# A change to a kernel

A Trainium2 kernel in raw Bass. Each change is traced through the code before it is run; then its result is given, and at the end why.

## The inputs

From the reference program:

~~~python
D_MODEL = 1024
BATCH = 1
SEQ = 1024
DEPTH = 1
N_MIXERS = 2
N_HGRN_LAYERS = (DEPTH + N_MIXERS - 1) // N_MIXERS
N_ATTN_LAYERS = (DEPTH - 1 + N_MIXERS - 1) // N_MIXERS
HGRN_HEAD_DIM = 128
HGRN_HEADS = D_MODEL // HGRN_HEAD_DIM
HGRN_CHUNK = 64
ATTN_HEADS = 16
ATTN_HEAD_DIM = D_MODEL // ATTN_HEADS
DILATED_GROUPS = ((128, 1), (512, 4), (2048, 16))
N_GROUPS = len(DILATED_GROUPS)
ATTN_BLOCK = 128
MLP_HIDDEN = 4 * D_MODEL
NORM_EPS = 1e-6
MIX_WIDTH = D_MODEL
CONV_WIDTH = MIX_WIDTH // 2
CONV_GROUPS = 8
CONV_K = 3
RET_WIDTH = MIX_WIDTH - CONV_WIDTH
RET_HEADS = 4
RET_HEAD_DIM = RET_WIDTH // RET_HEADS
RET_CHUNK = 128
ROPE_BASE = 10000.0
D_FF = 4 * D_MODEL
IN_COLS = 3 * CONV_WIDTH + 4 * RET_WIDTH
_drawn_inputs = setup_inputs
def setup_inputs(seed=0):
    out = dict(first_inputs(seed))
    for name, value in second_inputs(seed + 1).items():
        if name != "x":
            out[name + "_2"] = value
    return out
def setup_inputs(seed=0):
    import zlib
    import numpy as np
    out = dict(_drawn_inputs(seed))
    spreads = {}
    factors = {'hgrn_out_norm': 3.254, 'ret_norm_g_2': 3.215, 'norm_mlp': 2.721, 'conv_norm_g_2': 2.883}
    for name, (base, spread) in spreads.items():
        noise = np.random.default_rng([zlib.crc32(name.encode()), seed]).standard_normal(out[name].shape)
        drawn = base * np.exp(spread * noise) if base else spread * noise
        out[name] = __import__('jax').numpy.asarray(drawn.astype(out[name].dtype))
    for name, factor in factors.items():
        out[name] = (out[name] * factor).astype(out[name].dtype)
    return out
~~~

## The kernel

This version passes the check below. Parts that the changes do not touch are left out, as marked.

~~~python
from contextlib import ExitStack
import numpy as np
import concourse.bass as bass
from concourse import mybir
ALU = mybir.AluOpType
ACT = mybir.ActivationFunctionType
F32 = mybir.dt.float32
F32R = mybir.dt.float32r
U8 = mybir.dt.uint8
P = 128
D = 1024
S = 1024
KT = D // P
HALF = 512
NH = S // HALF
BLK = 128
NB = S // BLK
# ... lines 18 to 50 left out
HG_ORDER = ("v", "L7", "L0", "k", "L1", "kv", "L2", "T", "L3", "o", "L4", "L5", "L6", "back")
HG_NEWER = ("L0", "L1", "L2", "L3", "L4", "L5", "L6")
HG_OLDER = tuple(x for x in HG_ORDER if x not in HG_NEWER)
RET_ORDER = ("v", "kv", "o", "scores", "back", "k")
# ... lines 55 to 70 left out
        first = T_HGRN if n == 1 else T_HGRN2 + len(HG_ORDER) * (n - 2)
# ... lines 72 to 74 left out
    at = RET_ORDER.index(name)
# ... lines 76 to 87 left out
    n, stride, first = step
# ... lines 89 to 94 left out
    n, stride, first = step
# ... lines 96 to 98 left out
def build(nc, stream, x_t, gains, conv_w, lower_bound, head_rows, head_scalars, rope, ident_in, ones_in, masks_in, x_park, op_park, out_t):
    with ExitStack() as ctx:
        cursor = [(nc.sbuf_base + 63) // 64 * 64]
        def place(name, shape, dtype=F32, at=None):
            size = int(np.prod(shape[1:])) * (1 if dtype == U8 else 4)
            if at is None:
                at = cursor[0]
                cursor[0] += (size + 31) // 32 * 32
            return nc.alloc_sbuf_tensor_at(name, shape, dtype, offset=at)
# ... lines 108 to 113 left out
        KB = 1024
        at_x, at_r0, at_r1 = room(32 * KB), room(88 * KB), room(64 * KB)
        x_res = place("x_res", [P, KT, S], at=at_x)
        x_in = place("x_in", [P, KT, S], at=at_x)
        hi = [place(f"operand{r}_hi", [P, KT, S], F32R, at=a) for r, a in enumerate((at_r0, at_r1))]
        lo = [place(f"operand{r}_lo", [P, KT, S], F32R, at=a + 32 * KB) for r, a in enumerate((at_r0, at_r1))]
# ... lines 120 to 126 left out
        sq_sum = place("sq_sum", [P, NH, HALF], at=at_sum)
        g_in = place("g_in", [P, NH, HALF], at=at_sum)
        conv_u = place("conv_u", [P, S + 2], at=at_sum)
        at_work = at_r0 + 64 * KB
        work = place("work", [P, 4, HALF], at=at_work)
# ... lines 132 to 135 left out
        sig = place("sig", [P, NH, HALF], at=at_sig)
        sq_sum_g = place("sq_sum_g", [P, NH, HALF], at=at_inv)
# ... lines 138 to 162 left out
        op_hi = [place(f"wino{n}_hi", [P, 2, HALF], F32R, at=at_r1 + n * 8 * KB) for n in range(7)]
        op_lo = [place(f"wino{n}_lo", [P, 2, HALF], F32R, at=at_r1 + n * 8 * KB + 4 * KB) for n in range(7)]
        op_raw = [place(f"wino{n}", [P, 2, HALF], at=at_r1 + n * 8 * KB + 4 * KB) for n in range(7)]
        stage = place("stage", [P, 4, HALF], at=at_r1 + 56 * KB)
# ... lines 167 to 173 left out
        at_xop = [at_r0 + n * KB for n in (0, 8, 32, 40, 64, 72, 80)]
        xop_hi = [place(f"xop{n}_hi", [P, 2, HALF], F32R, at=at_xop[n]) for n in range(7)]
        xop_lo = [place(f"xop{n}_lo", [P, 2, HALF], F32R, at=at_xop[n] + 4 * KB) for n in range(7)]
        xop_raw = [place(f"xop{n}", [P, 2, HALF], at=at_xop[n] + 4 * KB) for n in range(7)]
        y_hi, y_lo = [None] * 7, [None] * 7
        for op, m, half in ((B11, 4, 0), (T1, 4, 1), (B21, 6, 0), (B22, 6, 1)):
            y_hi[op] = hi[0][:, m:m + 2, half * HALF:(half + 1) * HALF]
            y_lo[op] = lo[0][:, m:m + 2, half * HALF:(half + 1) * HALF]
        swapped = [place(f"swapped{n}", [P, 2, 2, HALF], F32R, at=at_x + n * 8 * KB) for n in range(len(SWAPPED))]
        for n, op in enumerate(SWAPPED):
            y_hi[op], y_lo[op] = swapped[n][:, 0], swapped[n][:, 1]
        y_raw = [None] * 8
        for n, op in enumerate((B11, B12, B21, T1)):
            y_raw[op] = place(f"y_raw{n}", [P, 2, HALF], at=at_r1 + (32 + 4 * n) * KB)
        for n, op in enumerate(SWAPPED):
            y_raw[op] = place(f"swapped_raw{n}", [P, 2, HALF], at=at_x + n * 8 * KB + 4 * KB)
        x_sq = place("x_sq", [P, NH, HALF], at=at_xop[T4])
# ... lines 191 to 196 stand in the diff
        r_k_t = place("ret_k_t", [P, NB, P], at=a + 4 * KB)
        r_v = place("ret_v", [P, NB, P], at=a + 8 * KB)
        r_state = place("ret_state", [P, NB, P], at=a + 12 * KB)
        a = at_r1 + 32 * KB
        r_q = place("ret_q", [P, S], at=a)
        r_k = place("ret_k", [P, S], at=a + 4 * KB)
        r_cos = place("ret_cos", [P, S], at=a + 8 * KB)
        r_sin = place("ret_sin", [P, S], at=a + 12 * KB)
        r_qx = place("ret_q_xi", [P, S], at=a + 16 * KB)
        r_v_t = place("ret_v_t", [P, S], at=a + 20 * KB)
# ... lines 207 to 209 left out
        prod_ps = ctx.enter_context(nc.psum_tensor("prod_ps", [P, 4, HALF], F32))
# ... lines 211 to 221 left out
        prod = sem("prod")
# ... lines 223 to 259 left out
        sq_ready = sem("sq_ready")
        norm_sum = sem("norm_sum")
# ... lines 262 to 284 left out
        banks = [prod_ps[:, n] for n in range(4)] + [side_ps[:, 0, 0:HALF], side_ps[:, 0, HALF:S]]
# ... lines 286 to 291 left out
        def plain_h(m):
            return [plain_raw[:, m + n % 2, (n // 2) * HALF:(n // 2 + 1) * HALF] for n in range(4)]
        Y_ORDER = SWAPPED + (T1,)
        PLAIN_ORDER = [piece for m in range(0, KT, 2) for piece in ((m, 0), (m + 1, 1), (m, 1), (m + 1, 0))]
        H_ORDER = (B11, T1, T2, B21, B22, T3, T4)
        def square_home(m, half):
            if m < X_WINO:
                return x_sq[:, half]
            if m < KT - 1:
                return x_raw[:, m + 1, half * HALF:(half + 1) * HALF]
            return stage[:, 0] if half else last_sq[:]
        early_product = side_ps[:, 0, HALF:S]
# ... lines 304 to 311 left out
        def _(sp):
# ... lines 313 to 323 left out
            def load_x(half, k):
                tok = slice(half * HALF, (half + 1) * HALF)
# ... lines 326 to 342 left out
            def two(n):
                return x_res[:, 2 * n:2 * n + 2]
# ... lines 345 to 348 left out
            def mlp(u_before, u0, index):
# ... lines 350 to 353 left out
                def fetch_behind(g, r, u, n):
                    if n < 2:
                        sp.wait_ge(up_prod, at(g, 14, 7 * (first_up + r) + (3, 5)[n]))
                    else:
                        sp.wait_ge(prod, at(g, 16, 2 * (u0 + u) + 4))
# ... lines 359 to 403 left out
            for k in range(KT):
# ... lines 405 to 407 left out
                sp.dma_start(x_res[:, k], x_t[k]).then_inc(x_again[k], 16)
# ... lines 409 to 411 left out
            for half in range(NH):
                for k in range(KT):
                    tok = slice(half * HALF, (half + 1) * HALF)
                    sp.wait_ge(final_tile, half * KT + k + 1)
                    sp.dma_start(out_t[k, :, tok], x_res[:, k, tok]).then_inc(stored, 16)
            sp.wait_ge(stored, 16 * NH * KT)
        @block.gpsimd
        def _(pool):
            def split_unit(u, slot, slot_free=None):
# ... lines 421 to 423 left out
                elif not (isinstance(u, int) and u < 2):
                    pool.wait_ge(prod, u * 2 - 2)
                pool.sem_inc(high_begun, 1)
# ... lines 427 to 433 left out
            def split_after_late_start(u, slot, seen):
# ... lines 435 to 441 left out
                pool.wait_ge(prod, u * 2 - 2)
# ... lines 443 to 450 left out
            def split_pair(u, slot, q):
# ... lines 452 to 464 left out
                pool.sem_inc(high_made, 1)
            def split_upper(u, r):
                pool.wait_ge(w_landed[1], u * 8 + 8)
                pool.wait_ge(prod, u * 2 - 2)
                pool.sem_inc(high_begun, 1)
# ... lines 470 to 481 left out
            def split_both(u, q):
# ... lines 483 to 499 left out
                for slot in range(2):
                    low(a22_lo[slot][:], w_raw[:, slot, 6:8], more_hi[slot][:, 4:6], 7 + slot).then_inc(w_split, 1)
                    pool.sem_inc(high_made, 1)
            def split_mlp(u0, index):
# ... lines 504 to 524 left out
                def add_gained(m):
                    pool.wait_ge(sq_ready, 32 + 4 * m + 4)
# ... lines 527 to 536 left out
                pool.sem_inc(w_split, PAIRS)
                pool.sem_inc(high_made, PAIRS)
                for slot in range(2):
                    pool.sem_inc(w_landed[slot], 16 * PAIRS // 2)
# ... lines 541 to 571 left out
        def _(pe):
# ... lines 573 to 577 left out
            def tiles(slot, half, region, ks, count=None, into=None):
                into = prod_ps[:, 2 * slot + half] if into is None else into
                act = slice(half * HALF, (half + 1) * HALF)
                for k in ks:
                    if count is not None:
                        pe.wait_ge(*count(k, half))
                    w_h, w_l = w_hi[:, slot, k], w_lo[:, slot, k]
                    a_h, a_l = hi[region][:, k, act], lo[region][:, k, act]
                    nc.tensor.matmul(into, w_h, a_h, start=(k == 0), stop=False)
                    nc.tensor.matmul(into, w_h, a_l, start=False, stop=False)
                    last = nc.tensor.matmul(into, w_l, a_h, start=False, stop=(k == KT - 1))
                return last
            def product(u, slot, half, region, count=None, mid=None):
                begin(u, slot, half)
                tiles(slot, half, region, range(KT // 2), count)
                if mid is not None:
                    mid()
                tiles(slot, half, region, range(KT // 2, KT), count).then_inc(prod, 1)
            def by_tile_then_half(ready, before):
                return lambda k, half: (ready, before + (2 * k + half + 1))
            def late_start(u, region, count, after):
                for b in range(4):
                    begin(u + b // 2, b // 2, b % 2)
                    last = tiles(b // 2, b % 2, region, range(KT - 1), count)
# ... lines 602 to 605 left out
                for b in range(4):
                    tiles(b // 2, b % 2, region, [KT - 1], count).then_inc(prod, 1)
            def units(u0, pairs, region, first=0):
                with pe.Fori(first, pairs) as j:
                    for slot in range(2):
                        for half in range(NH):
                            product(j * 2 + (u0 + slot), slot, half, region)
# ... lines 613 to 652 left out
            flat_sum = sq_sum[:].rearrange("p h t -> p (h t)")
            flat_sum_g = sq_sum_g[:].rearrange("p h t -> p (h t)")
            def norm_sums(t, count, total=flat_sum, chunks=range(NB)):
                all_taken(t)
                pe.wait_ge(norm_sum, count)
                sums(t % 2, total, chunks=chunks)
# ... lines 659 to 662 left out
            def stage_start(u, region, count, t_norm, sums_count, roots):
                product(u, 0, 0, region, count)
                norm_sums(t_norm, sums_count)
                product(u, 0, 1, region, count)
                norm_spread(t_norm + 1, roots)
                product(u + 1, 1, 0, region)
                product(u + 1, 1, 1, region)
            def hgrn_iteration(n, par, mid_start=False):
# ... lines 671 to 703 left out
                def chunk_kv():
                    if older:
                        taken_from(hgrn_step(n, "v"))
                        taken_from(hgrn_step(n, "k"))
                        blocks_128(pair_free(hgrn_step(n, "kv")), lambda c: h_k_t[:, c], lambda c: h_v[:, c], NB - 1)
# ... lines 709 to 734 left out
                for j, (uu, slot, half) in enumerate(slots):
                    if mid_start and j < 5:
                        continue
                    product(uu, slot, half, 0, mid=mids[j])
# ... lines 739 to 743 left out
            for _ in range(WARM_PRODUCTS):
                nc.tensor.matmul(prod_ps[:, 3], sig[:, 0, 0:P], sig[:, 0], start=True, stop=True)
            def tiles_as_split(u, count):
                for k in range(KT):
                    if k % 2 == 0 and k < 6:
                        pe.wait_ge(first_split[u], k // 2 + 1)
                    elif k == 6:
                        pe.wait_ge(w_split, u + 1)
                    last = tiles(u, 0, 0, [k], count)
                return last
            tiles_as_split(0, x_count).then_inc(prod, 1)
            tiles_as_split(1, None)
            tiles(0, 1, 0, range(KT), x_count).then_inc(prod, 1)
            tiles(1, 1, 0, range(KT)).then_inc(prod, 2)
            pe.wait_ge(w_split, 3)
            tiles(0, 0, 0, range(KT // 2), into=early_product)
            pe.wait_ge(tables_in, 16 * 3)
            norm_sums(T_NORM0, 1)
            tiles(0, 0, 0, range(KT // 2, KT - 1), into=early_product)
            norm_spread(T_NORM0 + 1, 1)
            tiles(0, 0, 0, [KT - 1], into=early_product).then_inc(prod, 1)
# ... lines 765 to 782 left out
            def wino(into, slot, which, operand, first):
                for kk in range(2):
                    w_h, w_l = weight(slot, which, kk)
                    a_h, a_l = operand[0][:, kk], operand[1][:, kk]
                    nc.tensor.matmul(into, w_h, a_h, start=first and kk == 0, stop=False, skip_group_check=not first)
                    nc.tensor.matmul(into, w_h, a_l, start=False, stop=False, skip_group_check=not first)
                    mm = nc.tensor.matmul(into, w_l, a_h, start=False, stop=kk == 1, skip_group_check=not first)
# ... lines 790 to 793 left out
            def end_sums(half):
                t = T_NORM4 + 2 * half
                (pair_free if half else all_taken)(t)
                pe.wait_ge(norm_sum, 6 + half)
# ... lines 798 to 804 left out
            def last_down(u, h_count, order):
                def piece(n, ks, count=None):
                    m, half = order[n]
                    act = slice(half * HALF, (half + 1) * HALF)
                    into = prod_ps[:, 2 * (m % 2) + half]
                    for k in ks:
                        if count is not None:
                            pe.wait_ge(*count(k, half))
                        at_w = 4 * (m % 2) + k
                        w_h, w_l = w_hi[:, m // 2 % 2, at_w], w_lo[:, m // 2 % 2, at_w]
                        a_h, a_l = hi[1][:, k, act], lo[1][:, k, act]
                        nc.tensor.matmul(into, w_h, a_h, start=k == 0, stop=False)
                        nc.tensor.matmul(into, w_h, a_l, start=False, stop=False)
                        mm = nc.tensor.matmul(into, w_l, a_h, start=False, stop=k == WINO - 1)
                    return mm
                def bank_of(n):
                    m, half = order[n]
                    return m % 2, half
                def whole(n):
                    m, half = order[n]
                    pe.wait_ge(w_split, u + m // 2 + 1)
                    ahead = [p for p in range(n) if bank_of(p) == bank_of(n)][-1]
                    pe.wait_ge(evac, 2 * u + ahead + 1)
                    piece(n, range(WINO)).then_inc(prod, 1)
                pe.wait_ge(w_split, u + 1)
                pe.wait_ge(evac, 2 * u - 4)
                for n in (0, 2, 3):
# ... lines 832 to 841 stand in the diff
                    for n in range(13, 16):
                        whole(n)
                    return
                end_sums(0)
                whole(13)
                end_spread(0)
                whole(14)
                whole(15)
                end_sums(1)
                end_spread(1)
            def mlp(u0, index, before, h_before, t_norm, count, roots):
# ... lines 853 to 872 left out
                def pairs(g):
                    for p in range(PAIRS):
# ... lines 875 to 905 left out
                        wino(bank_a[p % 2], slot, S3, h_op[T3], False).then_inc(prod, 2)
                def upper(into, i, half, first, start, mid=None):
                    act = slice(half * HALF, (half + 1) * HALF)
                    for kk in range(KT - X_WINO):
# ... lines 910 to 912 left out
                        if kk == 2 and mid is not None:
                            mid()
# ... lines 915 to 917 left out
                        nc.tensor.matmul(into, w_h, a_h, start=not more, stop=False, skip_group_check=not first)
                        nc.tensor.matmul(into, w_h, a_l, start=False, stop=False, skip_group_check=not first)
                        mm = nc.tensor.matmul(into, w_l, a_h, start=False, stop=kk == KT - X_WINO - 1,
# ... lines 921 to 924 left out
                def first_up_pair(u, into, after_p3, after_p7):
                    b_u, b_v, b_w, b_z = into
# ... lines 927 to 950 left out
                    wino(b_u, 0, A22, x_op[T4], False).then_inc(prod, 2)
                    upper(b_v, 0, 1, False, True).then_inc(up_prod, 1)
                    upper(b_u, 1, 0, False, True).then_inc(prod, 2)
                def up_pair(g, r, q, u, into, both_split=True, new=False, behind_down=False, fetched=False, in_last=None):
                    b_u, b_v, b_w = into[:3]
                    u += u0
                    def half(bank, slot, which, op, first, part, y_wait=None):
# ... lines 958 to 962 left out
                        if slot and y_wait is not None:
                            if new:
                                pe.wait_ge(y_ready, 4 * index + (2, 1, 3, 4)[y_wait])
                            elif fetched and y_wait:
                                pe.wait_ge(op_back[y_wait - 1], at(g, 16, 16 * (first_group + 1)))
                        return wino(bank, slot, which, (x_op, y_op)[slot][op], first and slot == 0)
                    def both(*product, y_wait=None):
                        half(bank, 0, *product)
                        return half(bank, 1, *product, y_wait=y_wait)
# ... lines 972 to 997 left out
                    half(b_u, 0, A22, T4, False, None).then_inc(prod, 2)
# ... lines 999 to 1001 left out
                    half(b_u, 1, A22, T4, False, None, 3).then_inc(prod, 2)
# ... lines 1003 to 1006 left out
                first_up_pair(u0, near_banks, lambda: norm_sums(t_norm, count), lambda: norm_spread(t_norm + 1, roots))
# ... lines 1008 to 1012 left out
                def h_count(k, half):
                    return h_ready, h_before + PLAIN_ORDER.index((k, half)) + 1
                last_down(u, h_count, LAST_ORDER if index else TILE_ORDER)
            mlp(U_MLP1, 0, 32, 0, T_NORM1, 2, HEADS1 + 2)
            def ret_old(n, name):
                pair = all_taken(ret_step(n, name))
                if name == "v":
                    pe.wait_ge(v_t_ready, n + 1)
                    turn(pair, r_v_t)
                elif name == "kv":
                    blocks_128(pair, lambda c: r_k_t[:, c], lambda c: r_v[:, c], NB - 1)
                elif name == "o":
                    pe.wait_ge(states_ready, n + (HEADS1 + 1))
                    outputs(pair, r_v, r_s, r_state, r_qx)
                else:
                    pe.wait_ge(o_normed, n + (HEADS1 + 1))
                    turn(pair, o_keep)
# ... lines 1030 to 1038 left out
            def both_sums(half):
                pe.wait_ge(norm_sum, 3 + half)
                if half:
                    pe.wait_ge(gained_added, KT)
                for n, total in enumerate((flat_sum, flat_sum_g)):
                    if half == 0:
                        pair_free(T_NORM2 + n)
                    sums((T_NORM2 + n) % 2, total, chunks=half_chunks(half), finished=half == 1)
            def both_norms():
                pe.wait_ge(rms_paired, 1)
                norm_spread(T_NORM2 + 2, HEADS1 + 3, 1)
                spread((T_NORM2 + 3) % 2)
            def ret_iteration(n, par, first=False):
                u = n * 3 + U_IN2
                s0, s1 = par, 1 - par
                def old(name):
# ... lines 1055 to 1066 stand in the diff
                product(u + 2, s0, 0, 0)
                if not first:
                    ret_new(n, "scores")
                product(u + 2, s0, 1, 0, mid=None if first else lambda: ret_old(n - 1, "back"))
                if first:
                    ret_new(n, "scores")
                ret_new(n, "k")
            ret_iteration(0, 0, True)
            ret_iteration(1, 1)
            with pe.Fori(1, HEADS2 // 2) as i:
# ... lines 1077 to 1079 left out
            product(U_G2, 0, 0, 0, mid=lambda: ret_old(last_head, "v"))
            ret_old(last_head, "kv")
            product(U_G2, 0, 1, 0)
            ret_old(last_head, "o")
            product(U_G2 + 1, 1, 0, 0)
            product(U_G2 + 1, 1, 1, 0)
            product(U_G2 + 2, 0, 0, 0)
            ret_old(last_head, "back")
            product(U_G2 + 2, 0, 1, 0)
            for half in range(NH):
                product(U_G2 + 3, 1, half, 0)
# ... lines 1091 to 1100 left out
            for j in range(CONV_TILES):
                for part in range(3):
                    u = U_CONV + 3 * j + part
                    product(u, u % 2, 0, 0)
                    if j and part == 1:
                        conv_spread(j - 1)
                    product(u, u % 2, 1, 0, mid=(lambda: conv_sums(j - 1)) if j and part == 0 else None)
# ... lines 1108 to 1113 left out
        def _(dve):
            def tokens(half):
                return slice(half * HALF, (half + 1) * HALF)
            def bank(slot, half):
                return prod_ps[:, 2 * slot + half]
            def wait_prod(u, half):
                dve.wait_ge(prod, u * 2 + (half + 1))
# ... lines 1121 to 1125 left out
            def factor(t, chunks=slice(0, NB)):
                nc.vector.tensor_scalar(one_norm[:, chunks], done_step(t)[:, chunks], 1.0 / D, EPS,
                                        ALU.mult, ALU.add).then_inc(taken(t), 1)
# ... lines 1129 to 1134 left out
            def scaled(dst, u, slot, half, product=None):
                wait_prod(u, half)
                nc.vector.tensor_tensor(dst, bank(slot, half) if product is None else product, inv_rms[:, tokens(half)], ALU.mult
                                        ).then_inc(evac, 1)
            nc.vector.memset(sig[:, 0], 0.0).then_inc(warm, 1)
            nc.vector.memset(sq_sum[:], 0.0)
            dve.wait_ge(gains_in, 16)
            def add_squares(half, slot, total, count):
                dve.wait_ge(sq_ready, count)
                return nc.vector.tensor_tensor(total[:, half], total[:, half], work[:, slot], ALU.add)
            def low_part(src, m, half, region, gain_row, count):
                dve.wait_ge(u_high, count)
                nc.vector.scalar_tensor_tensor(
                    lo[region][:, m, tokens(half)], src[:, m, tokens(half)], gain[:, gain_row, m:m + 1],
                    hi[region][:, m, tokens(half)].bitcast(F32), ALU.mult, ALU.subtract
                ).then_inc(u_ready, 1)
            def add_first(n):
# ... lines 1152 to 1155 left out
                add_squares(n // KT, n % 4, sq_sum, n + 1).then_inc(sq_added, 1)
            for k in range(KT):
                low_part(x_in, k, 0, 0, G_MIX1, k + 1)
            dve.wait_ge(params_in, 16 * 3)
            nc.vector.tensor_tensor(lb[:, 1], lb[:, 0], lb[:, 0], ALU.subtract).then_inc(lb_step, 1)
            for k in range(KT):
                low_part(x_in, k, 1, 0, G_MIX1, KT + k + 1)
# ... lines 1163 to 1172 left out
            nc.vector.tensor_scalar(lb[:, 4], lb[:, 3], -1.0, 1.0, ALU.mult, ALU.add)
# ... lines 1174 to 1176 left out
            dve.sem_inc(norm_sum, 1)
            factor(T_NORM0)
            nc.vector.tensor_copy(inv_rms[:, 0:HALF], done_step(T_NORM0 + 1)[:, 0:HALF])
            dve.drain()
            dve.wait_ge(half_spread, 1)
            dve.sem_inc(taken(T_NORM0 + 1), 1)
# ... lines 1183 to 1189 left out
            def gate_mul(o, gain_row, h, half, count):
                dve.wait_ge(g_sig, count)
                if o is ho:
                    dve.wait_ge(heads_back, h + 1)
                nc.vector.scalar_tensor_tensor(g_in[:, half], g_in[:, half], gain[:, gain_row, h:h + 1],
                                               sig[:, half], ALU.mult, ALU.mult)
# ... lines 1196 to 1198 left out
            def gate_low(h, half, count):
                dve.wait_ge(u_high, count)
# ... lines 1201 to 1203 left out
            def norm_factor(count):
                dve.wait_ge(o_squared, count)
                nc.vector.tensor_reduce(one_norm, o_sq[:].rearrange("p (c v) -> p c v", c=NB),
                                        mybir.AxisListType.X, ALU.add)
                dve.drain()
                nc.vector.tensor_scalar(one_norm, one_norm, 1.0 / P, EPS, ALU.mult, ALU.add)
# ... lines 1210 to 1216 left out
            def hgrn_iteration(n, par):
# ... lines 1218 to 1267 left out
                def second(j):
# ... lines 1269 to 1271 left out
                    elif j >= 4:
                        dve.wait_ge(q_sig, n * 2 + (j - 3))
                        q = h_q[par][:, tokens(j - 4)]
                        last = nc.vector.scalar_tensor_tensor(q, q, float(P) ** -0.5, sig[:, j - 4],
# ... lines 1276 to 1293 left out
                if older:
                    step = hgrn_step(n, "kv")
                    kv = done_step(step).rearrange("p (c v) -> p c v", c=NB)
                    nc.vector.tensor_copy(h_state[:, 1], kv[:, 0])
                    for c in range(1, NB - 1):
                        dve.drain()
                        last = nc.vector.scalar_tensor_tensor(
                            h_state[:, c + 1], h_state[:, c], h_d[LEVELS - 1][:, c:c + 1], kv[:, c],
                            ALU.mult, ALU.add)
                    last.then_inc(taken(step), 1)
                    dve.drain()
                    dve.sem_inc(states_ready, 1)
# ... lines 1306 to 1330 left out
                if project:
                    dve.wait_ge(gates, n * 2 + 2)
                    at = slice(n, n + 1) if static else bass.ds(n, 1)
                    nc.vector.tensor_scalar(h_d[0][:], h_d[0][:], lb[:, 4, at], lb[:, 3, at], ALU.mult, ALU.add)
# ... lines 1335 to 1351 left out
            hgrn_iteration(HEADS1 + 1, 1)
            def gate(u0, o, gain_row, h, half, g_before, high_before):
                gate_take(u0, h, half)
                gate_mul(o, gain_row, h, half, g_before + 2 * h + half + 1)
                gate_low(h, half, high_before + 2 * h + half + 1)
            for h in range(6, HEADS1):
                for half in range(NH):
                    gate(U_G1, ho, G_OUT1, h, half, 0, 16)
            def advance(u0, make_operand, gain_row, high_before, sq_before, with_gain=False):
                dve.drain()
# ... lines 1362 to 1379 stand in the diff
                        if half == 0 and m % 2 == 0 and m < 2 * len(SWAPPED):
                            dve.wait_ge(x_back[m // 2], 16 * PARKS[0])
                        nc.vector.tensor_tensor(x_res[:, m, tokens(half)], bank(m % 2, half),
# ... lines 1383 to 1392 stand in the diff
            def weight_sums(landed, slot_free, slot):
                dve.wait_ge(w_landed[slot], landed)
                dve.wait_ge(*slot_free)
                raw, made = w_raw[:, slot], s12[slot]
                nc.vector.tensor_tensor(made[:, 0:2], raw[:, 4:6], raw[:, 6:8], ALU.add)
                dve.drain()
                nc.vector.tensor_tensor(made[:, 2:4], made[:, 0:2], raw[:, 0:2], ALU.subtract
                                        ).then_inc(w_sum, 1)
            def more_weight_sums(slot, slot_free=None):
                raw, made = w_raw[:, slot], s34[slot]
# ... lines 1403 to 1408 left out
            def advance_to_mlp(u0, index, gain_row, high_before, sq_before, t_norm, reload=False):
                dve.drain()
                nc.vector.memset(sq_sum[:], 0.0)
                def finish(m, half):
                    n = 2 * m + half + 1
                    if m >= X_WINO:
                        low_part(x_res, m, half, 0, gain_row, high_before + n)
                    dve.wait_ge(sq_ready, sq_before + n)
                    nc.vector.tensor_tensor(sq_sum[:, half], sq_sum[:, half], square_home(m, half), ALU.add)
# ... lines 1418 to 1438 left out
                def first_weights():
                    u = u0 + KT
                    weight_sums(u * 8 + 16, (prod, 2 * u - 2), 0)
# ... lines 1442 to 1444 left out
                for m in range(KT):
                    for half in range(NH):
# ... lines 1447 to 1449 left out
                        nc.vector.tensor_tensor(x_res[:, m, tokens(half)], bank(m % 2, half),
                                                x_res[:, m, tokens(half)], ALU.add).then_inc(evac, 1)
                        if m or half:
                            finish(*divmod(2 * m + half - 1, 2))
                        if (m, half) in extra:
                            extra[m, half]()
                finish(KT - 1, 1)
                dve.drain()
                dve.sem_inc(norm_sum, 1)
# ... lines 1459 to 1461 left out
                for n, (op, other) in enumerate(((T2, T1), (T3, B12))):
                    dve.wait_ge(x_parked[n], 16 * (index * PARKS[0] + 1))
                    for kk in range(2):
                        part = nc.vector.scalar_tensor_tensor(
                            y_raw[op][:, kk], x_res[:, 6 + kk, tokens(1)], gain[:, gain_row, 6 + kk:7 + kk],
# ... lines 1467 to 1475 left out
            def mlp(u0, index, h_before, t_norm, finish):
# ... lines 1477 to 1490 left out
                def take(g, p, name, m, half, src):
# ... lines 1492 to 1494 left out
                    nc.vector.tensor_tensor(x_res[:, m, tokens(half)], src, x_res[:, m, tokens(half)],
                                            ALU.add).then_inc(down_taken, 1)
                def nothing():
                    pass
                def finish_up(g, r, u, b, h, before22=nothing, before12=nothing, before21=nothing, before11=nothing,
# ... lines 1500 to 1505 left out
                    def end_c12():
                        nc.vector.tensor_tensor(c12, b_v, c21, ALU.add)
# ... lines 1508 to 1514 left out
                    nc.vector.tensor_tensor(c12, b_w, c12, ALU.add)
# ... lines 1516 to 1520 left out
                    nc.vector.tensor_tensor(c22, b_u, c22, ALU.add).then_inc(up_taken, 1)
                    before22()
                    dve.drain()
                    if start:
                        wait_up(6)
                        nc.vector.tensor_tensor(c22, b_z, c22, ALU.add)
# ... lines 1527 to 1533 left out
                def sums(g, u, slot, free=None):
                    if free is None:
                        free = prod, at(g, 16, 2 * (u0 + u) - 2)
# ... lines 1537 to 1549 left out
                def near_phase(g):
# ... lines 1551 to 1554 left out
                    combine(T2, op_raw[T3][:], stage_b11, ALU.add)
# ... lines 1556 to 1567 left out
                def take_pairs(g):
                    for p in range(PAIRS):
# ... lines 1570 to 1587 left out
                        dve.wait_ge(prod, at(g, 16, 2 * (u0 + 6 + p) + 2))
                        nc.vector.tensor_tensor(x_res[:, m + 1, tokens(1)], a, x_res[:, m + 1, tokens(1)],
                                                ALU.add).then_inc(evac, 2)
                        if p < PAIRS - 1:
                            sums(g, 8 + p, p % 2)
                        else:
                            more_weight_sums(1, (prod, at(g, 16, 2 * (u0 + 11) - 2)))
# ... lines 1595 to 1624 left out
                def plain_lows(m, h):
                    for n, (k, half) in enumerate(PLAIN_ORDER[2 * m:2 * m + 4]):
# ... lines 1627 to 1632 left out
                dve.sem_inc(taken(t_norm + 1), 1)
                plain_lows(2, plain_h(2))
                finish(u0 + PLAIN_DOWN[index])
            mlp(U_MLP1, 0, 0, T_NORM1, lambda u: advance(u, True, G_END1_MIX2, 48, 32, with_gain=True))
            t = T_NORM2
            nc.vector.tensor_scalar(tok_rms[:, 0, :, 0], done_step(t)[:, 0:NB], 1.0 / D, EPS,
                                    ALU.mult, ALU.add).then_inc(taken(t), 1)
# ... lines 1640 to 1645 left out
            nc.vector.tensor_scalar(tok_rms[:, 1, :, 0], tok_rms[:, 1, :, 0], EPS, None, ALU.add)
# ... lines 1647 to 1658 left out
            def end_of_block1(*tiles):
                for m in tiles:
                    nc.vector.scalar_tensor_tensor(x_res[:, m], x_res[:, m], gain[:, G_END1, m:m + 1],
# ... lines 1662 to 1677 left out
            def ret_states(n):
                step = ret_step(n, "kv")
                kv = done_step(step).rearrange("p (c v) -> p c v", c=NB)
# ... lines 1681 to 1688 left out
                dve.sem_inc(states_ready, 1)
            def ret_out(n):
# ... lines 1691 to 1693 left out
                dve.sem_inc(o_kept, 1)
# ... lines 1695 to 1702 left out
            def ret_iteration(n, par, first=False):
                u, s0, s1 = n * 3 + U_IN2, par, 1 - par
# ... lines 1705 to 1720 left out
                dve.sem_inc(qk_ready, 1)
# ... lines 1722 to 1736 left out
                dve.sem_inc(v_t_ready, 1)
# ... lines 1738 to 1769 left out
            def conv_factor(j):
                t = T_CONV + 2 * j
                nc.vector.tensor_scalar(tok_rms[:, 0].rearrange("p c g -> p (c g)"),
                                        done_step(t)[:, 0:2 * NB], 1.0 / CONV_GROUP, EPS,
                                        ALU.mult, ALU.add).then_inc(taken(t), 1)
# ... lines 1775 to 1781 left out
            def conv_y(j):
# ... lines 1783 to 1786 left out
                dve.sem_inc(y_full, 2)
# ... lines 1788 to 1793 left out
            for j in range(CONV_TILES):
                u = U_CONV + 3 * j
                scaled(conv_u[:, 2:2 + HALF], u, u % 2, 0)
                if j:
                    conv_factor(j - 1)
                scaled(conv_u[:, 2 + HALF:], u, u % 2, 1)
# ... lines 1800 to 1802 left out
                for half in range(NH):
                    scaled(sig[:, half], u + 1, (u + 1) % 2, half)
                    dve.drain()
                    part = conv_u[:, 2 + half * HALF:2 + (half + 1) * HALF]
                    nc.vector.tensor_tensor(part, part, sig[:, half], ALU.mult)
# ... lines 1808 to 1811 left out
                for tap in (1, 2):
                    dve.drain()
                    nc.vector.scalar_tensor_tensor(o_keep[:], conv_u[:, tap:tap + S], cw[:, tap, j:j + 1],
                                                   o_keep[:], ALU.mult, ALU.add)
                for half in range(NH):
                    scaled(sig[:, half], u + 2, u % 2, half)
                    dve.drain()
                    nc.vector.tensor_tensor(o_keep[:, tokens(half)], o_keep[:, tokens(half)], sig[:, half],
                                            ALU.mult)
                dve.drain()
                dve.sem_inc(o_kept, 1)
# ... lines 1823 to 1826 left out
            def last_advance(u0):
                dve.drain()
                nc.vector.memset(sq_sum[:], 0.0)
                tokens_of = [slice(h * NB // 2, (h + 1) * NB // 2) for h in range(NH)]
                def take(n):
# ... lines 1832 to 1834 left out
                    dve.wait_ge(prod, 2 * u0 + n + 1)
                    nc.vector.tensor_tensor(x_res[:, m, tokens(half)], bank(m % 2, half),
                                            x_res[:, m, tokens(half)], ALU.add).then_inc(evac, 1)
                def add(n):
                    if n and LAST_ORDER[n - 1][1] == LAST_ORDER[n][1]:
                        dve.drain()
                    add_squares(LAST_ORDER[n][1], 2 * ((n + 1) % 2), sq_sum, 81 + n)
                def half_summed():
                    dve.drain()
                    dve.sem_inc(norm_sum, 1)
                def finals(half, tiles):
                    t = T_NORM4 + 2 * half + 1
                    rms = done_step(t)[:, tokens(half)]
                    for m in tiles:
                        nc.vector.scalar_tensor_tensor(
                            x_res[:, m, tokens(half)], x_res[:, m, tokens(half)], gain[:, G_FINAL, m:m + 1],
                            rms, ALU.mult, ALU.mult).then_inc(final_tile, 1)
                first_half = 2 * KT - 4
                for n in range(first_half):
                    take(n)
                    if n:
                        add(n - 1)
                add(first_half - 1)
# ... lines 1858 to 1860 left out
                add(first_half)
                take(first_half + 1)
                add(first_half + 1)
# ... lines 1864 to 1866 left out
                add(first_half + 2)
                take(first_half + 3)
                finals(0, range(3, 4))
                add(first_half + 3)
# ... lines 1871 to 1877 left out
        def _(act):
# ... lines 1879 to 1882 left out
            def tokens(half):
                return slice(half * HALF, (half + 1) * HALF)
            act.wait_ge(warm, 1)
            nc.scalar.activation(sig[:, 1, 0:8], sig[:, 0, 0:8], ACT.Square)
            act.wait_ge(gains_in, 16)
            def high_part(src, m, half, gain_row):
                nc.scalar.activation(hi[0][:, m, tokens(half)], src[:, m, tokens(half)], ACT.Copy,
                                     scale=gain[:, gain_row, m:m + 1]).then_inc(u_high, 1)
            def first_square(n):
                if n >= 4:
                    act.wait_ge(sq_added, n - 3)
                nc.scalar.activation(work[:, n % 4], x_in[:, n % KT, tokens(n // KT)], ACT.Square).then_inc(sq_ready, 1)
# ... lines 1895 to 1905 left out
            def root(count, view):
                act.wait_ge(var_ready, count)
# ... lines 1908 to 1910 left out
            nc.scalar.activation(inv_rms[:, HALF:S], side_ps[:, 1, HALF:S], ACT.Copy).then_inc(half_spread, 1)
            def sigmoid_g(u0, h, half):
                act.wait_ge(evac, 2 * (u0 + h) + half + 1)
                nc.scalar.activation(sig[:, half], g_in[:, half], ACT.Sigmoid).then_inc(g_sig, 1)
# ... lines 1915 to 1917 left out
            def squares_o(count):
                act.wait_ge(o_kept, count - HEADS1)
                nc.scalar.activation(o_sq[:], o_keep[:], ACT.Square).then_inc(o_squared, 1)
# ... lines 1921 to 1941 left out
            def take_o(n):
                step = hgrn_step(n, "o")
                o = done_step(step)
                nc.scalar.activation(o_sq[:], o, ACT.Square).then_inc(o_squared, 1)
                nc.scalar.activation(o_keep[:], o, ACT.Copy).then_inc(taken(step), 1)
            def take_back(n):
# ... lines 1948 to 1951 left out
                act.sem_inc(heads_back, 1)
            def hgrn_iteration(n, par):
# ... lines 1954 to 1959 left out
                def q_sigmoid(half):
                    act.wait_ge(evac, g + (half + 5))
                    nc.scalar.activation(sig[:, half], h_q[par][:, tokens(half)], ACT.Sigmoid
# ... lines 1963 to 2036 left out
            gate_high(10)
            gate_sigmoid(11)
            take_back(HEADS1 + 1)
            gate_high(11)
            for j in range(12, 2 * HEADS1):
                gate_sigmoid(j)
                gate_high(j)
            def advance(u0, make_operand, gain_row, with_gain=False):
                for m in range(KT):
                    for half in range(NH):
# ... lines 2047 to 2059 stand in the diff
                nc.scalar.activation(w_hi[:, slot, 0:4], w_raw[:, slot, 0:4], ACT.Copy).then_inc(w_high, 1)
            def high_s12(slot, sums_made):
                act.wait_ge(w_sum, sums_made)
                nc.scalar.activation(w_hi[:, slot, 4:8], s12[slot][:], ACT.Copy).then_inc(w_high, 1)
            def high_s34(slot, sums_made):
                act.wait_ge(w_sum, sums_made)
                nc.scalar.activation(more_hi[slot][:, 0:4], s34[slot][:], ACT.Copy).then_inc(w_high, 1)
            def high_a22(slot):
                nc.scalar.activation(more_hi[slot][:, 4:6], w_raw[:, slot, 6:8], ACT.Copy).then_inc(w_high, 1)
            def weight_highs(landed, slot_free, slot, sums_before, fourth=None):
                act.wait_ge(w_landed[slot], landed)
                act.wait_ge(prod, slot_free)
# ... lines 2072 to 2077 left out
            def advance_to_mlp(u0, index, gain_row):
# ... lines 2079 to 2083 left out
                def scale(m, half):
                    op = (B21, B22)[half] if m >= 2 else (B11, T3)[half]
                    nc.scalar.activation(xop_raw[op][:, m % 2], x_res[:, m, tokens(half)], ACT.Copy,
                                         scale=gain[:, gain_row, m:m + 1]).then_inc(x_scaled, 1)
                for m in range(KT):
                    for half in range(NH):
# ... lines 2090 to 2092 left out
                        else:
                            high_part(x_res, m, half, gain_row)
                        nc.scalar.activation(square_home(m, half), x_res[:, m, tokens(half)], ACT.Square
                                             ).then_inc(sq_ready, 1)
# ... lines 2097 to 2099 left out
                        elif (m, half) == (2, 0):
                            high_of(T1, 1)
                        elif (m, half) == (3, 1):
# ... lines 2103 to 2108 left out
                            act.sem_inc(u_high, 2 * X_WINO)
                        elif (m, half) == (6, 1):
# ... lines 2111 to 2113 left out
            def mlp(u0, index, count, finish):
# ... lines 2115 to 2124 left out
                def relu_copy(g, r, u, h, b):
                    act.wait_ge(prod, at(g, 16, 2 * (u0 + u) + 4))
# ... lines 2127 to 2130 left out
                def squares_early(g, r, h, then=None):
                    for n, at_h in enumerate((0, 3)):
                        act.wait_ge(h_made, at(g, 4, 2 * (first_up + r) + n + 1))
                        nc.scalar.activation(h[at_h], h[at_h], ACT.Square).then_inc(h_sq, 1)
                        if then is not None:
                            then(n)
                def squares_late(g, r, u, h, b, then=None, between=None, behind=None):
                    act.wait_ge(evac, at(g, 16, 2 * (u0 + u) + 2))
                    nc.scalar.activation(h[2], h[2], ACT.Square).then_inc(h_sq, 1)
# ... lines 2140 to 2147 left out
                    nc.scalar.activation(h[1], h[1], ACT.Square).then_inc(h_sq, 1)
# ... lines 2149 to 2152 left out
                def unit_free(g, u):
                    act.wait_ge(prod, at(g, 16, 2 * (u0 + u) - 2))
# ... lines 2155 to 2225 left out
                def scale_new():
                    row = (G_MLP1, G_MLP2)[index]
                    for op, m, half in ((B11, 4, 0), (B12, 4, 1), (B21, 6, 0)):
                        for kk in range(2):
                            part = nc.scalar.activation(y_raw[op][:, kk], x_res[:, m + kk, tokens(half)], ACT.Copy,
# ... lines 2231 to 2253 left out
                root(count, one_norm)
# ... lines 2255 to 2289 left out
                finish(u0 + PLAIN_DOWN[index])
            mlp(U_MLP1, 0, HEADS1 + 2, lambda u: advance(u, True, G_END1_MIX2, True))
            act.wait_ge(prod, 2 * U_IN2)
# ... lines 2293 to 2321 left out
            def last_squares(u0):
                for n, (m, half) in enumerate(LAST_ORDER):
                    act.wait_ge(evac, 2 * u0 + n + 1)
                    nc.scalar.activation(work[:, 2 * ((n + 1) % 2)], x_res[:, m, tokens(half)], ACT.Square
                                         ).then_inc(sq_ready, 1)
# ... lines 2327 to 2330 left out
    first = ("P1", "P5", "P6", "P2", "P3")
# ... lines 2332 to 2357 left out
    half = P // 2
# ... lines 2359 to 2435 left out
~~~

## The check

Each version is built for the chip and then run in the instruction-level simulator with its race detector on. The run must end, and the outputs must be finite and agree with the reference within bounds. A version can fail by a data race, a semaphore race, a deadlock, NaN or inf, wrong values, a read of memory that it has not written, or a refusal by the build. The simulator fills memory that was never written with NaN and refuses most reads of bytes that still belong to an earlier tile.

## Change 1, to the kernel above

~~~diff
--- before.py
+++ after.py
@@ -191,6 +191,11 @@
         x_raw = place("x_raw", [P, KT, S], at=at_r0 + 32 * KB)
         last_sq = place("last_sq", [P, HALF], at=at_sig + 2 * KB)
         plain_raw = place("plain_raw", [P, KT, S], at=at_r1 + 32 * KB)
+        LATE_PIECES = tuple((n, gained) for n in range(10, 2 * KT) for gained in range(2 - n % 2))
+        late_sq = place("late_sq", [P, 8, HALF], at=at_r0 + 72 * KB)
+        def late_home(n, gained):
+            i = LATE_PIECES.index((n, gained))
+            return late_sq[:, i] if i < 8 else work[:, i - 8]
         ro = place("ret_o", [P, HEADS2, S], at=at_r1)
         a = at_r1 + 16 * KB
         r_s = place("ret_scores", [P, NB, BLK], at=a)
@@ -832,10 +837,12 @@
                     piece(n, (0, 1), h_count)
                 pe.wait_ge(evac, 2 * u - 2)
                 piece(1, (0, 1), h_count)
-                for n in range(4):
+                for n in range(2):
                     piece(n, (2,), h_count)
-                for n in range(4):
+                for n in range(2):
                     piece(n, (3,), h_count).then_inc(prod, 1)
+                for n in range(2, 4):
+                    piece(n, (2, 3), h_count).then_inc(prod, 1)
                 for n in range(4, 13):
                     whole(n)
                 if order is not LAST_ORDER:
@@ -1055,12 +1062,13 @@
                     return None if first else lambda: ret_old(n - 1, name)
                 count = by_tile_then_half(u_ready, 48) if first else None
                 product(u, s0, 0, 0, count, mid=old("v"))
+                if not first:
+                    ret_old(n - 1, "kv")
+                product(u, s0, 1, 0, count)
                 if first:
                     both_sums(0)
+                    both_sums(1)
                 else:
-                    ret_old(n - 1, "kv")
-                product(u, s0, 1, 0, count, mid=(lambda: both_sums(1)) if first else None)
-                if not first:
                     ret_old(n - 1, "o")
                 product(u + 1, s1, 0, 0, mid=both_norms if first else None)
                 product(u + 1, s1, 1, 0)
@@ -1362,18 +1370,21 @@
                 nc.vector.memset(sq_sum[:], 0.0)
                 if with_gain:
                     nc.vector.memset(sq_sum_g[:], 0.0)
-                def finish(m, half, low_last=False):
+                def add_late(piece, gained):
+                    half = piece % 2
+                    dve.wait_ge(sq_ready, sq_before + 2 * piece + gained + 1)
+                    total = sq_sum_g if gained else sq_sum
+                    nc.vector.tensor_tensor(total[:, half], total[:, half], late_home(piece, gained), ALU.add)
+                def finish(m, half):
                     n = 2 * m + half + 1
-                    if make_operand and not low_last:
+                    if make_operand:
                         low_part(x_res, m, half, 0, gain_row, high_before + n)
-                    if with_gain:
+                    if not with_gain:
+                        add_squares(half, 2 * (n % 2), sq_sum, sq_before + n)
+                    elif (n - 1, 0) not in LATE_PIECES:
                         add_squares(half, 2 * (n % 2), sq_sum, sq_before + 2 * n - 1)
                         if half == 0:
                             add_squares(half, 2 * (n % 2) + 1, sq_sum_g, sq_before + 2 * n)
-                    else:
-                        add_squares(half, 2 * (n % 2), sq_sum, sq_before + n)
-                    if make_operand and low_last:
-                        low_part(x_res, m, half, 0, gain_row, high_before + n)
                 for m in range(KT):
                     for half in range(NH):
                         wait_prod(u0 + m, half)
@@ -1383,10 +1394,15 @@
                                                 x_res[:, m, tokens(half)], ALU.add).then_inc(evac, 1)
                         if m or half:
                             finish(*divmod(2 * m + half - 1, 2))
+                finish(KT - 1, 1)
                 if with_gain:
-                    dve.drain()
-                    dve.sem_inc(norm_sum, 1)
-                finish(KT - 1, 1, with_gain)
+                    for n, (piece, gained) in enumerate(LATE_PIECES):
+                        if gained == 0 and piece % 2 == 0 and n:
+                            dve.drain()
+                        if piece == 2 * KT - 1 and gained == 0:
+                            dve.drain()
+                            dve.sem_inc(norm_sum, 1)
+                        add_late(piece, gained)
                 dve.drain()
                 dve.sem_inc(norm_sum, 1)
             X_ORDER = (B11, T1, B21, B22, T2, T3, T4)
@@ -2047,13 +2063,14 @@
                         act.wait_ge(evac, 2 * (u0 + m) + half + 1)
                         if make_operand:
                             high_part(x_res, m, half, gain_row)
-                        slot = 2 * ((half + 1) % 2)
-                        nc.scalar.activation(work[:, slot], x_res[:, m, tokens(half)], ACT.Square
-                                             ).then_inc(sq_ready, 1)
+                        slot, n = 2 * ((half + 1) % 2), 2 * m + half
+                        late = with_gain and (n, 0) in LATE_PIECES
+                        nc.scalar.activation(late_home(n, 0) if late else work[:, slot], x_res[:, m, tokens(half)],
+                                             ACT.Square).then_inc(sq_ready, 1)
                         if with_gain:
                             if half and m >= 2:
                                 act.wait_ge(gained_added, m - 1)
-                            into = sig[:, m % 2] if half else work[:, slot + 1]
+                            into = sig[:, m % 2] if half else late_home(n, 1) if late else work[:, slot + 1]
                             nc.scalar.activation(into, x_res[:, m, tokens(half)], ACT.Square,
                                                  scale=gain[:, G_END1, m:m + 1]).then_inc(sq_ready, 1)
             def high_raw(slot):
~~~

### Trace

1. Hunks in order.
   - Hunk 1: adds `LATE_PIECES`, `late_sq` (`[P, 8, HALF]` F32 at `at_r0 + 72 * KB`) and `late_home`, which spills into `work`.
   - Hunk 2: PE `last_down`, order of k steps 2 and 3 over the first four pieces. PSUM banks of `prod_ps`, semaphores `h_ready` and `prod`.
   - Hunk 3: PE `ret_iteration`, `both_sums(0)` and `both_sums(1)` now both follow the two first products. `norm_sum`, `gained_added`, side PSUM.
   - Hunk 4: DVE `advance`, `add_late` and a new `finish`. `sq_sum`, `sq_sum_g`, `sq_ready`.
   - Hunk 5: DVE tail loop over `LATE_PIECES` with drains and the two `norm_sum` increments.
   - Hunk 6: ACT `advance`, destination of late squares.

2. Late indices. `n` runs 10..15 with two entries for even and one for odd: (10,0),(10,1),(11,0),(12,0),(12,1),(13,0),(14,0),(14,1),(15,0), nine in all. Entries 0..7 go to `late_sq[:, 0..7]`, entry 8, (15,0), goes to `work[:, 0]`. Each slot is 512*4 = 2 KiB, so `late_sq` covers r0+72 to r0+88 KiB. The room is 88 KiB and `work` covers 64 to 72, so there is neither an overrun nor an overlap with `work`. `hi[0]` and `lo[0]` end at 64 KiB. No cursor growth, since `at` is given.

3. Who else holds 72..88? The printed tenants are `xop5` and `xop6` (offsets 72 and 80) and `x_sq` at `at_xop[T4]`. Could PE still be reading an x operand when ACT writes piece 10? The x operands are read by `wino(..., x_op[...])` in the up products. ACT waits `evac >= 2*(u0+5)+0+1`, DVE raises that after `wait_prod(u0 + 5, 0)`, and that product comes after every up product on PE. The Trainium skill states that matmuls start and complete in program order, so those reads are over. Are `sig`, `sq_sum` or `inv_rms` there? `advance_to_mlp` fills `sq_sum` and `last_sq` (in `at_sig + 2 * KB`) while the xop buffers are being made or are still to be read, so the passing kernel keeps these live beside xop; an overlap with 72..88 would already destroy operands. Other tenants may be placed in omitted lines; that cannot be settled here.

4. `work` slots. Early pieces: half 0 writes slots 2 and 3, half 1 writes slot 0. DVE reads `2 * (n % 2)` with n = piece+1: piece 8 reads 2, piece 9 reads 0. These agree. Does piece 15 overwrite slot 0 before piece 9 is added? Piece 9 is added in `finish(4, 1)`, called after take 10 and before take 11. ACT's piece 15 waits `evac >= 2*u0+16`, raised by take 15. DVE is strict FIFO, so the add precedes it. The write is ordered.

5. `sq_ready` counts. ACT gives two increments per piece: piece p plain is 32+2p+1, gained 32+2p+2. `add_late(10,0)` waits 53, `(10,1)` waits 54, `(15,0)` waits 63. For early piece 3, n=4: 32+7 = 39 = 32+2*3+1. All match. Odd gained squares still go to `sig[:, m % 2]`, and the pool's wait `32 + 4 * m + 4` (64 at m=7) is the second increment of piece 2m+1. `act.wait_ge(gained_added, m - 1)` remains. Both `late_home(n, 1)` and `work[:, slot + 1]` are reached only for half 0, so `.index` never misses.

6. Read-after-write on DVE among the accumulations. The skill warns that DVE order alone does not make a same-engine read after write safe.
   - Early adds: `add(10)` to `sq_sum[:, 0]` follows the add of piece 8. That one was issued before take 10, and `sq_ready` 53 comes from an ACT square that waited for take 10's `evac`; the chain covers it.
   - (10,1): `sq_sum_g[:, 0]`, last written for piece 8, same chain. (11,0): `sq_sum[:, 1]`, last written for piece 9 before take 11; `sq_ready` 55 needs take 11.
   - (12,0): `gained == 0 and piece % 2 == 0 and n` is true, drain. (12,1) and (13,0) use other targets, whose last writers were drained. (14,0): drain. (14,1): drained predecessor. (15,0): drain, then the increment, then the add; (13,0) is already drained. The final drain precedes the second increment.
   
   No accumulation pair is left open.

7. Meaning of `norm_sum`. At the first increment all half 0 adds, plain and gained up to 14, are done and drained. After it DVE writes only `sq_sum[:, 1]` of the totals. `both_sums(0)` reads half 0 chunks at `norm_sum >= 3`; `both_sums(1)` waits 4 and also `gained_added >= KT` for the pool's half. Totals hold every piece once: plain 0..9 early and 10..15 late; gained half 0 early for 0,2,4,6,8 and late for 10,12,14. Values keep the same order of addition per accumulator.

8. `finish` now does `low_part` always first. `high_before + n` still matches ACT's `high_part` order, and `u_ready` still rises in piece order. Low 15 no longer waits for the squares, and nothing in it needs them. `low_part` writes `lo[0]`, below 64 KiB.

9. PE `last_down`. Pieces 0..3 start with k 0 and 1. Now k=2 for 0,1, k=3 for 0,1 with increments, then k=2,3 for piece 2 and then 3. `piece(n, (2, 3), h_count)` returns the last matmul, so one `prod` increment per piece, in order 0,1,2,3 as before. `stop=k == WINO - 1` still falls on k=3, as the old code's final k shows. Each piece has its own bank in tile order, hence no `start` clears another's bits. For `LAST_ORDER` the four are the same open pieces as before; none is reopened. Could piece 0 at k=3 wait for an h made only after a product? DVE runs `plain_lows(2, plain_h(2))` before `finish(...)`, covering `PLAIN_ORDER[4:8]`, which is k=2 and 3. No cycle. Waits are at-least comparisons, so the new order is harmless.

10. PE `ret_iteration`, first. `product(u, s0, 0, 0, count)` and the half 1 product need `u_ready` up to 48+16 = 64, given by `finish(7, 1)`, now ahead of the late loop. They also need earlier evacuations, all done by takes. Then `both_sums(0)` and `both_sums(1)`. Does DVE need a sum before finishing those lows? It does not: `done_step(T_NORM2)` comes after `advance`. Does the pool's `gained_added` need PE to pass `both_sums`? It waits on `sq_ready`, from ACT. Its unit splits wait on `prod`, whose sequence is unchanged and now never sits behind the sums. `pair_free` is still called once per step, at half 0. For n > 0 the order kv, product, o is unchanged: the old `mid` was None there.

11. Successors. ACT after `advance` waits `prod >= 2*U_IN2`, which does not by itself order it behind the late adds. A write to `work` or 72..88 before they finish would be a race. What ACT and the pool write next lies in omitted lines, as does any table load into that range. The norm path itself (`root`) waits on DVE's `var_ready`, later than the adds.

12. Weighing. Counts, drains, totals and wait order all close. The riskiest new access is ACT's write of `late_sq` over the old xop space; ACT's `evac` wait in `advance`, behind `wait_prod`, closes it against the printed readers. What remains is an unprinted tenant or an early successor write, which would be a data race. The forecast is a pass.

Verdict before the run: it passes the check (chance of passing: 82 in 100).

### Result

The version passed the check. It also gave the right result on a Trainium2 chip.

## Why change 1 passed

A near version failed with a data race:

~~~text
RaceCondition: Single-core race (core 0)
READ(sq_sum_59) without proper synchronization with prior op WRITE(sq_sum_59) which is DVE instruction #1267, but this READ is only synchronized with DVE instructions through #1263.
Prior Instruction I-11377 : DVE TensorTensor wait:S[sq_ready]>=53 out=[dt.float32@sq_sum_59_set:[[1024, 128], [1, 512]]] in=[dt.float32@sq_sum_59_set:[[1024, 128], [1, 512]], dt.float32@late_sq_162_set:[[4096, 128], [1, 512]]] op=AluOpType.add 
[cut]
~~~

From that version to this one:

~~~diff
--- before.py
+++ after.py
@@ -1395,15 +1395,13 @@
                         if m or half:
                             finish(*divmod(2 * m + half - 1, 2))
-                if with_gain:
-                    for piece, gained in LATE_PIECES:
-                        if piece % 2 == 0:
-                            add_late(piece, gained)
-                    dve.drain()
-                    dve.sem_inc(norm_sum, 1)
                 finish(KT - 1, 1)
                 if with_gain:
-                    for piece, gained in LATE_PIECES:
-                        if piece % 2:
-                            add_late(piece, gained)
+                    for n, (piece, gained) in enumerate(LATE_PIECES):
+                        if gained == 0 and piece % 2 == 0 and n:
+                            dve.drain()
+                        if piece == 2 * KT - 1 and gained == 0:
+                            dve.drain()
+                            dve.sem_inc(norm_sum, 1)
+                        add_late(piece, gained)
                 dve.drain()
                 dve.sem_inc(norm_sum, 1)
~~~

It could most easily have broken where late squares accumulate into `sq_sum[:, 0]`. All sixteen takes are issued before the late loop, so the `sq_ready` wait of piece 12 (57) orders its add behind take 12 but not behind the add of piece 10. The near version issued (10,0), (10,1), (12,0) with no drain between. Its message names the prior write: `wait:S[sq_ready]>=53`, output `sq_sum`, input `late_sq`, which is `add_late(10, 0)`, DVE #1267. The reader was ordered only through #1263. The reading instruction is cut from the message; it is likely the add of (12,0).

In this version `if gained == 0 and piece % 2 == 0 and n:` puts `dve.drain()` before (12,0) and (14,0), and another drain stands before (15,0) and the `norm_sum` increment. The adds for (13,0) and (14,1) therefore also find their predecessors, (11,0) and (12,1), drained. Piece 10 needs no drain: `sq_ready` 53 comes from a square that waited for take 10's `evac`, and take 10 was issued after the add of piece 8.

The rule is in the message and in the Trainium skill's VectorE page: DVE issue order alone does not make a same-engine read after write safe.

The trace in hindsight. The forecast was right. Step 6 decided it, testing each accumulator pair against a drain or the `evac` to `sq_ready` chain; its pairs and counts recount correctly.

Step 10 is false where it says `prod` "now never sits behind the sums": `product(u + 1, s1, 0, 0, ...)` is issued after both `both_sums` calls, and `both_sums(1)` waits `gained_added` for `KT`. Only the two products of `u` are ahead of them.

The pool's order around `gained_added` (step 10), other tenants of the 72 to 88 KiB range (step 3), the piece order of `LAST_ORDER` (step 9) and later writers of that range (step 11) rested on left-out lines. The passing check settles these for the simulator; the separate chip run gave the right result.

To carry over. When accumulations are deferred past the steps that used to separate them, check every read of an accumulator against its previous write for a drain or a waited semaphore chain that starts at an increment on that write or on a later compute instruction of its engine.
